# A change to a kernel

A Trainium2 kernel in raw Bass. Each change is traced through the code before it is run; then its result is given, and at the end why.

## The inputs

From the reference program:

~~~python
D_MODEL = 1024
BATCH = 1
SEQ = 512
DEPTH = 1
CHUNK = 64
MIX_WIDTH = D_MODEL
M_HEADS = 4
M_HEAD_DIM = 128
M_WIDTH = M_HEADS * M_HEAD_DIM
CONV_WIDTH = 4
A_HEADS = 4
A_HEAD_DIM = 128
A_WIDTH = A_HEADS * A_HEAD_DIM
IDX_HEADS = 4
IDX_DIM = 64
TOPK_KEYS_MAX = 256
Q_BLOCK = 128
ROPE_THETA = 500000.0
ROPE_FRACTION_DIV = 4
N_EXPERTS = 64
N_GROUPS = 8
TOPK_GROUPS = 4
TOPK_EXPERTS = 8
D_EXPERT = 256
D_SHARED = 256
ROUTE_SCALE = 2.5
EXPERT_BLOCK = 512
NORM_EPS = 1e-6
STAB_INIT = -1e30
SPLIT_SIZES = (M_WIDTH, M_WIDTH, M_WIDTH, M_WIDTH, M_HEADS, M_HEADS, A_WIDTH, A_HEAD_DIM, A_HEAD_DIM, IDX_HEADS * IDX_DIM, IDX_DIM, IDX_HEADS)
IN_DIM = 4 * M_WIDTH + 2 * M_HEADS + A_WIDTH + 2 * A_HEAD_DIM + IDX_HEADS * IDX_DIM + IDX_DIM + IDX_HEADS
kernel_name = "hymba_mlstm_dsa_moe_block"
_drawn_inputs = setup_inputs
def setup_inputs(seed: int = 0) -> dict:
    key = jax.random.key(seed)
    ks = jax.random.split(key, 32)
    L, D = DEPTH, D_MODEL
    def nrm(k, shape, scale):
        return jax.random.normal(k, shape, jnp.float32) * scale
    def gain(k, shape):
        return 1.0 + 0.02 * jax.random.normal(k, shape, jnp.float32)
    return {
        "x": nrm(ks[0], (BATCH, SEQ, D), 1.0),
        "c": nrm(ks[1], (BATCH, D), 1.0),
        "w_ada": nrm(ks[2], (L, D, 6 * D), 0.3 * D ** -0.5),
        "b_ada": nrm(ks[3], (L, 6 * D), 0.02),
        "g_mix_pre": gain(ks[4], (L, D)),
        "g_mix_post": gain(ks[5], (L, D)),
        "g_ffn_pre": gain(ks[6], (L, D)),
        "g_ffn_post": gain(ks[7], (L, D)),
        "w_in": nrm(ks[8], (L, D, IN_DIM), D ** -0.5),
        "conv_w": nrm(ks[9], (L, CONV_WIDTH, 2 * M_WIDTH), CONV_WIDTH ** -0.5),
        "conv_b": nrm(ks[10], (L, 2 * M_WIDTH), 0.02),
        "b_igate": nrm(ks[11], (L, M_HEADS), 0.1),
        "b_fgate": jnp.linspace(3.0, 6.0, M_HEADS, dtype=jnp.float32)[None, :] + nrm(ks[12], (L, M_HEADS), 0.02),
        "g_mlstm_head": gain(ks[13], (L, M_WIDTH)),
        "g_idx_k": gain(ks[14], (L, IDX_DIM)),
        "b_idx_k": nrm(ks[15], (L, IDX_DIM), 0.02),
        "w_out": nrm(ks[16], (L, MIX_WIDTH, D), MIX_WIDTH ** -0.5),
        "w_router": nrm(ks[17], (L, D, N_EXPERTS), D ** -0.5),
        "b_router": nrm(ks[18], (L, N_EXPERTS), 0.01),
        "w_exp_gate": nrm(ks[19], (L, N_EXPERTS, D, D_EXPERT), D ** -0.5),
        "w_exp_up": nrm(ks[20], (L, N_EXPERTS, D, D_EXPERT), D ** -0.5),
        "w_exp_down": nrm(ks[21], (L, N_EXPERTS, D_EXPERT, D), D_EXPERT ** -0.5),
        "w_sh_gate": nrm(ks[22], (L, D, D_SHARED), D ** -0.5),
        "w_sh_up": nrm(ks[23], (L, D, D_SHARED), D ** -0.5),
        "w_sh_down": nrm(ks[24], (L, D_SHARED, D), D_SHARED ** -0.5),
    }
def setup_inputs(seed=0):
    import zlib
    import numpy as np
    out = dict(_drawn_inputs(seed))
    spreads = {}
    factors = {'g_mix_pre': 4.184,
     'g_mix_post': 6.293,
     'g_ffn_pre': 2.804,
     'g_ffn_post': 8.0,
     'conv_b': 8.0,
     'b_igate': 8.0,
     'g_mlstm_head': 7.945,
     'g_idx_k': 6.413,
     'b_idx_k': 6.936}
    for name, (base, spread) in spreads.items():
        noise = np.random.default_rng([zlib.crc32(name.encode()), seed]).standard_normal(out[name].shape)
        drawn = base * np.exp(spread * noise) if base else spread * noise
        out[name] = __import__('jax').numpy.asarray(drawn.astype(out[name].dtype))
    for name, factor in factors.items():
        out[name] = (out[name] * factor).astype(out[name].dtype)
    return out
~~~

## The kernel

This version passes the check below. Parts that the changes do not touch are left out, as marked.

~~~python
from contextlib import ExitStack
import numpy as np
import concourse.bass as bass
from concourse import mybir
F32 = mybir.dt.float32
FR = mybir.dt.float32r
BF16 = mybir.dt.bfloat16
I32 = mybir.dt.int32
ALU = mybir.AluOpType
ACT = mybir.ActivationFunctionType
AX = mybir.AxisListType
P = 128
SEQ = 512
D = 1024
NT = SEQ // P
KC = D // P
# ... lines 17 to 24 left out
E_N = 64
# ... lines 26 to 35 left out
CAP = P
MAX_EXTRA = SEQ * 8 // CAP
STEPS = (SEQ - 1) // CAP
MEAN = SEQ * 8 // E_N
SIZES = [*range(MEAN - 16, CAP, 8), CAP]
# ... lines 41 to 54 left out
K_ID = 0
# ... lines 56 to 86 left out
    for half, at_cos, at_sin in ((ROT_A, K_COSA, K_SINA), (ROT_I, K_COSI, K_SINI)):
# ... lines 88 to 99 left out
SLOTS = 4
# ... lines 101 to 105 left out
LAST_ROW = [("last", 5, q) for q in range(4)]
ITEMS = [("nat", n, 0) for n in range(5)] + [("qk", n, 0) for n in range(QK_PIECES)] + [("nat", n, 0) for n in range(5, 8)]
# ... lines 108 to 110 left out
def stage_in(nc, A, G):
    with ExitStack() as own:
        def sb(name, shape, dt=F32):
            return own.enter_context(nc.sbuf_tensor(name, shape, dt))
        G.used, held = [], G.held[0]
# ... lines 116 to 118 left out
        k, nat, qkc, rows, maskb, cols, ps = G.k, G.nat, G.qkc, G.rows, G.maskb, G.cols, G.ps
        ident = k[:, K_ID:K_ID + P]
# ... lines 121 to 176 left out
        s_whi = sem("w_hi_ready")
# ... lines 178 to 183 left out
        s_zero = sem("conv_pad_zero")
# ... lines 185 to 192 left out
        s_sc = sem("indexer_summed")
# ... lines 194 to 200 left out
        freed, count = [], {"ada": 0, "row": 0, "last": 0}
# ... lines 202 to 236 left out
        def _(pool):
            step = Chain(pool, pch)
            nc.gpsimd.memset(rows[:, :, :], 0.0).then_inc(s_zero, 1)
            nc.gpsimd.memset(raw[:, :, 0:CONV - 1], 0.0).then_inc(s_zero, 1)
            def low_part(m):
                n = KC * width(ITEMS[m])
                pool.wait_ge(s_whi, m + 1)
# ... lines 244 to 275 left out
            for m in range(7, len(ITEMS)):
                low_part(m)
                if m - 7 < len(LAST_ROW):
                    pool.wait_ge(s_scaled, m - 6)
                    slot = place[LAST_ROW[m - 7]] % SLOTS
# ... lines 281 to 288 left out
        def _(act):
# ... lines 290 to 292 left out
            act.dma_start(bcol[:, :, :], A["b_ada"][0, 0:2 * D].rearrange("(s p c) -> p s c", s=2, c=KC)).then_inc(s_in, 16)
# ... lines 294 to 300 left out
            act.wait_ge(s_zero, 1)
            act.dma_start(rows[0:1, :, :], A["b_ada"][:, 2 * D:6 * D].rearrange("a (s d) -> a s d", s=4)).then_inc(s_bias, 16)
# ... lines 303 to 313 left out
            def high_part(m):
                n = KC * width(ITEMS[m])
                slot = arrived(act, ITEMS[m])
                if m >= 2:
                    act.wait_ge(s_nat, first[m - 1])
                nc.scalar.activation(whi[:, m % 2, 0:n], stage[:, slot, 0:n], ACT.Copy).then_inc(s_whi, 1)
# ... lines 320 to 346 left out
            for i in range(1, NT):
                for h in range(IH):
                    u = (i - 1) * IH + h
                    act.wait_ge(s_rel, u + 1)
                    if u >= 2:
                        act.wait_ge(s_sc, u - 1)
# ... lines 353 to 367 left out
            act.wait_ge(s_zero, 2)
            act.wait_ge(s_colsd, 1)
            act.wait_ge(s_sc, (NT - 1) * IH)
            for c in range(2 * HEADS):
# ... lines 372 to 378 left out
                if c % 2:
                    high_part(7 + c // 2)
                    q = c // 2
                    slot = arrived(act, LAST_ROW[q])
# ... lines 383 to 400 left out
        def _(dve):
            step = Chain(dve, dch)
            def modulation(piece, dst, s_done, n):
                _, s, q = piece
                slot = arrived(dve, piece)
# ... lines 406 to 417 left out
            for n, piece in enumerate(ADA):
                modulation(piece, acc[:, piece[1], :], s_ada_used, n)
                if n == 3:
# ... lines 421 to 423 left out
                    nc.vector.tensor_scalar(ss[:, NT:2 * NT], ss[:, 0:NT], 1.0 / D, EPS, ALU.mult, ALU.add).then_inc(s_ms, 1)
# ... lines 425 to 461 left out
            for i in range(1, NT):
                w = P * (i + 1)
                sc = maskb[:, i, 0:w]
                for h in range(IH):
                    u = (i - 1) * IH + h
                    dve.wait_ge(s_relu, u + 1)
                    if h:
                        dve.wait_ge(s_sc, u)
                        nc.vector.scalar_tensor_tensor(sc, relu[:, u % 2, 0:w], iwS[:, i, h:h + 1], sc,
                                                       ALU.mult, ALU.add).then_inc(s_sc, 1)
                    else:
                        nc.vector.tensor_scalar(sc, relu[:, u % 2, 0:w], iwS[:, i, h:h + 1], None, ALU.mult).then_inc(s_sc, 1)
# ... lines 474 to 485 left out
            dve.wait_ge(s_sc, (NT - 1) * IH)
# ... lines 487 to 504 left out
        def _(pe):
            pe.wait_ge(s_in, 16 * 8)
            nc.tensor.transpose(ps[:, 6, 0:44], colrows[:, :], ident[0:44, 0:44]).then_inc(s_cols, 1)
# ... lines 508 to 528 left out
            def project(m):
                kind, a, _ = ITEMS[m]
                w = width(ITEMS[m])
                pe.wait_ge(s_whi, m + 1)
# ... lines 533 to 582 left out
def stage_attention(nc, A, G):
    with ExitStack() as own:
        def sb(name, shape, dt=F32):
            return own.enter_context(nc.sbuf_tensor(name, shape, dt))
        G.last_used, G.used, held = G.used, [], G.held[1]
# ... lines 588 to 590 left out
        k, nat, qkc, rows, maskb, cols, ps = G.k, G.nat, G.qkc, G.rows, G.maskb, G.cols, G.ps
        catT, wout, arena = G.catT, G.wout, G.arena
        ident = k[:, K_ID:K_ID + P]
# ... lines 594 to 662 left out
        def _(sp):
            for n, name in enumerate(("g_mix_post", "g_ffn_pre", "g_ffn_post")):
                sp.dma_start(gains[:, n, :], A[name].broadcast_to([P, D])).then_inc(s_in, 16)
# ... lines 666 to 733 left out
        def _(dve):
# ... lines 735 to 828 left out
            def invert(u):
# ... lines 830 to 834 left out
                nc.vector.tensor_scalar(dinv[:, u % 2, :], ident, rinv[:, u % 2:u % 2 + 1], None, ALU.mult).then_inc(s_pn, 1)
# ... lines 836 to 961 left out
def stage_route(nc, A, G):
    with ExitStack() as own:
        def sb(name, shape, dt=F32):
            return own.enter_context(nc.sbuf_tensor(name, shape, dt))
        G.last_used = G.used
        def sem(name):
            return own.enter_context(nc.semaphore("route_" + name))
        k, rows, xt, ps, catT, wout = G.k, G.rows, G.xt, G.ps, G.catT, G.wout
        posm, gt = G.posm, G.gt
        ident = k[:, K_ID:K_ID + P]
# ... lines 972 to 1015 left out
        s_gu = sem("shared_gate_up")
# ... lines 1017 to 1027 left out
        def _(sp):
            sp.dma_start(xt[:, :, :], A["x"][0].rearrange("(i p) d -> p i d", p=P)).then_inc(s_xin, 16)
            sp.dma_start(br[:, :], A["b_router"].broadcast_to([P, E_N])).then_inc(s_in, 16)
# ... lines 1031 to 1035 left out
            for e in range(2):
                for m, name in enumerate(("w_exp_gate", "w_exp_up")):
                    sp.dma_start(G.w_gate_up[e][:, m], A[name][0, e].rearrange("(p c) f -> p c f", c=KC)).then_inc(G.s_wgu[e], 16)
            sp.dma_start(G.w_down[0], A["w_exp_down"][0, 0].rearrange("(f p) n -> p f n", p=P)).then_inc(G.s_wd[0], 16)
            for i in range(NT):
                sp.wait_ge(s_h2, i + 1)
                sp.dma_start(G.h2_rows[i * P:(i + 1) * P, :], h2n[:, i, :]).then_inc(s_hw, 16)
            sp.wait_ge(s_hw, 16 * NT)
            sp.wait_ge(s_h2T, 2 * NT)
            for m, name in enumerate(("w_exp_gate", "w_exp_up")):
                sp.dma_start(G.w_gate_up[2][:, m], A[name][0, 2].rearrange("(p c) f -> p c f", c=KC)).then_inc(G.s_wgu[2], 16)
# ... lines 1047 to 1053 left out
        def _(act):
# ... lines 1055 to 1078 left out
            nc.scalar.activation(sco[:, :, :], ps[:, 4, 0:NT * E_N].rearrange("p (i e) -> p i e", i=NT), ACT.Sigmoid).then_inc(s_sco, 1)
            for f in range(FC):
                act.wait_ge(s_gu, f + 1)
                nc.scalar.activation(sg[:, f, :], ps[:, f, :], ACT.Silu).then_inc(s_sg, 1)
        @block.vector
        def _(dve):
            step = Chain(dve, dch)
            def root(i, n):
                dve.wait_ge(s_sq, 2 * i + n + 1)
                nc.vector.tensor_scalar(ms[:, i, n:n + 1], ssq[:, i, n:n + 1], 1.0 / D, EPS, ALU.mult, ALU.add).then_inc(s_ms, 1)
# ... lines 1089 to 1094 left out
            for i in range(NT):
                root(i, 0)
                nc.vector.scalar_tensor_tensor(tmp, ps[:, 2 * i:2 * i + 2, :].rearrange("p a b -> p (a b)"), rt[:, i, 0:1],
                                               rows[:, 0, :], ALU.mult, ALU.mult).then_inc(s_yr, 1)
# ... lines 1099 to 1104 left out
                nc.vector.tensor_tensor(h2n[:, i, :], h2n[:, i, :], rows[:, 1, :], ALU.add).then_inc(s_h2, 1)
# ... lines 1106 to 1147 left out
            for n, at in enumerate((K_TOKH, K_TOKL)):
                for i in range(NT):
                    nc.vector.tensor_copy(gv[:, i, :, n], bc(k[:, at + i:at + i + 1], [P, E_N]))
# ... lines 1151 to 1155 left out
            pp = ps[:, 7, 0:NT * E_N].rearrange("p (i e) -> p i e", i=NT)
# ... lines 1157 to 1159 left out
            step(nc.vector.tensor_copy(n_e, ps[:, 7, NT * E_N:(NT + 1) * E_N]))
# ... lines 1161 to 1164 left out
            step(nc.vector.tensor_tensor_scan(cum, k[:, K_ONES:K_ONES + E_N], k_e, 0.0, ALU.mult, ALU.add))
# ... lines 1166 to 1171 left out
            step(nc.vector.tensor_scalar(diag[:, 0, :], ident, tab[:, 0:1], None, ALU.mult))
            nc.vector.tensor_scalar(diag[:, 1, :], ident, tab[:, 2:3], None, ALU.mult).then_inc(s_dg, 1)
# ... lines 1174 to 1179 left out
            nc.vector.tensor_copy(G.extra_tab[:, P:P + 1], cum[0:1, E_N - 1:E_N]).then_inc(s_tabd, 1)
            dve.wait_ge(s_tabd, 1)
        @block.tensor
        def _(pe):
            def project_out(i):
                for half in range(2):
                    for f in range(2 * HEADS):
                        ins = nc.tensor.matmul(ps[:, 2 * i + half, :], catT[:, f, i * P:(i + 1) * P],
                                               wout[:, f, 512 * half:512 * (half + 1)], start=f == 0, stop=f == 2 * HEADS - 1)
                ins.then_inc(s_y, 1)
            def turn(i):
                pe.wait_ge(s_h2, i + 1)
                for c in range(KC):
                    ins = nc.tensor.transpose(ps[:, 2 * i + c // 4, (c % 4) * P:(c % 4 + 1) * P], h2n[:, i, c:D:KC], ident)
                    if c % 4 == 3:
                        ins.then_inc(s_h2T, 1)
            def router(i):
                for c in range(KC):
                    ins = nc.tensor.matmul(ps[:, 4, i * E_N:(i + 1) * E_N], h2T[:, c, i * P:(i + 1) * P], wr[:, c, :],
# ... lines 1199 to 1201 left out
            def shared(f, m, t0, t1):
# ... lines 1203 to 1205 left out
                if m == 1 and t1 == SEQ:
                    ins.then_inc(s_gu, 1)
# ... lines 1208 to 1222 left out
            def places():
                pe.wait_ge(s_em, 1)
                for i in range(NT):
                    dst = ps[:, 7, i * E_N:(i + 1) * E_N]
# ... lines 1227 to 1229 left out
                for n in range(NT):
                    ins = nc.tensor.matmul(ps[:, 7, NT * E_N:(NT + 1) * E_N], ones, em[:, n, :], start=n == 0, stop=n == NT - 1)
                ins.then_inc(s_pos, 1)
            for m in range(2):
                shared(0, m, (NT - 1) * P, SEQ)
            shared(1, 0, 0, SEQ)
            places()
            shared(1, 1, 0, SEQ)
            pe.wait_ge(s_dg, 1)
            for n in range(2):
# ... lines 1240 to 1245 stand in the diff
        def sb(name, shape, dt=F32):
            return own.enter_context(nc.sbuf_tensor(name, shape, dt))
        def sem(name):
            return own.enter_context(nc.semaphore(name))
        k, ps, posm, gt = G.k, G.ps, G.posm, G.gt
        ident = k[:, K_ID:K_ID + P]
        wgu, wd = G.w_gate_up, G.w_down
        whi = sb("w_gate_up_hi", [P, 2, HALF, 2, DE], FR)
        wlo = sb("w_gate_up_lo", [P, 2, HALF, 2, DE], FR)
# ... lines 1255 to 1265 stand in the diff
        yb = sb("yb", [CAP, 2, D])
        ysh = [G.rows[:, 1, :], G.rows[:, 2, :], G.qkc[:, 4:6, :].rearrange("p c t -> p (c t)"),
               G.qkc[:, 6:8, :].rearrange("p c t -> p (c t)")]
        w_gate, w_up, w_down = A["w_exp_gate"][0], A["w_exp_up"][0], A["w_exp_down"][0]
        def load_gate_up(eng, e, slot, s_wgu):
            eng.dma_start(wgu[slot][:, 0], w_gate[e].rearrange("(p c) f -> p c f", c=KC)).then_inc(s_wgu, 16)
            eng.dma_start(wgu[slot][:, 1], w_up[e].rearrange("(p c) f -> p c f", c=KC)).then_inc(s_wgu, 16)
        def load_down(eng, e, slot, s_wd):
            eng.dma_start(wd[slot], w_down[e].rearrange("(f p) n -> p f n", p=P)).then_inc(s_wd, 16)
        def pick_rows(q, n, bank):
            q(nc.vector.tensor_reduce(found[:, n, :], ps[0:CAP, bank, 0:6].rearrange("p (a b) -> p a b", a=2), AX.X, ALU.add))
            f = found[:, n, 0:1]
# ... lines 1278 to 1288 stand in the diff
                return inner.enter_context(nc.semaphore(name))
            s_wgu, s_wd = G.s_wgu, G.s_wd
            dch = isem("dve_chain")
# ... lines 1292 to 1299 stand in the diff
            s_whi = isem("w_high_half")
            s_wlo = isem("w_low_half")
            s_gu = isem("gate_up_half_done")
            s_sg = isem("silu_done")
            s_u = isem("u_ready")
            s_ut = isem("u_transposed")
            s_uTd = isem("uT_copied")
            s_dn = isem("down_done")
            s_ya = isem("y_low_ready")
            s_yd = isem("y_high_ready")
            s_sc = isem("scattered")
            s_passed = isem("pool_waits_passed")
            s_zero = isem("xg_zero")
# ... lines 1313 to 1350 stand in the diff
                        move(sizes[0])
                        return
                    half = len(sizes) // 2
                    with pool.If(count > sizes[half - 1]):
                        by_size(count, sizes[half:], move)
                    with pool.Else():
                        by_size(count, sizes[:half], move)
# ... lines 1358 to 1397 stand in the diff
                    nc.scalar.activation(sg[:, :], ps[0:CAP, 2 + n % 2, 0:DE], ACT.Silu).then_inc(s_sg, 1)
                act.sem_inc(s_ya, 1)
                def store_shared(i):
                    act.wait_ge(s_sdn, i + 1)
                    nc.scalar.activation(ysh[i].rearrange("p (a b) -> p a b", a=2), ps[:, 4 + 2 * (i % 2):6 + 2 * (i % 2), :],
                                         ACT.Copy).then_inc(s_sdc, 1)
                    act.wait_ge(s_sdc, i + 1)
                    act.dma_start(G.y_rows[i * P:(i + 1) * P, :], ysh[i]).then_inc(s_yw, 16)
                high_half(0, 0, 0)
                high_half(0, 0, 1)
                store_shared(0)
                store_shared(1)
                store_shared(2)
                x_high(0, 0)
                store_shared(3)
                high_half(0, 1, 0)
                silu(0, 0)
# ... lines 1415 to 1421 stand in the diff
                        silu(t, n + 1)
                    if ahead(2):
                        x_high(t, n + 2)
                        high_half(t, n + 2, 1)
                    act.wait_ge(s_dn, e + 1)
                    act.wait_ge(s_sc, 16 * e + 16)
                    nc.scalar.activation(yb[:, n % 2, 0:512], ps[0:CAP, 4, :], ACT.Copy,
                                         scale=found[:, n, 1:2]).then_inc(s_ya, 1)
                turns(act, step)
            @block.vector
            def _(dve):
                LINKS = 2
                count = [0]
                def build_pick(e, slot):
                    for i in range(NT):
                        ins = nc.vector.tensor_scalar(pick[:, slot, i, :], k[:, K_IOTA:K_IOTA + CAP],
                                                      posm[:, bass.ds(NT * e + i, 1)], None, ALU.is_equal)
                    ins.then_inc(s_pick, 1)
                def read_found(e, n):
                    count[0] = 0
                    def q(ins):
                        count[0] += 1
                        ins.then_inc(dch, 1)
                        dve.wait_ge(dch, LINKS * e + count[0])
# ... lines 1446 to 1452 stand in the diff
                    dve.wait_ge(s_xhi, e + 1)
                    nc.vector.tensor_tensor(xlo[:, :, :], ps[:, 0:2, :].rearrange("p b (c t) -> p (b c) t", t=P)[:, :, 0:CAP],
                                            xhi[:, :, :].bitcast(F32), ALU.subtract).then_inc(s_xlo, 1)
                def multiply(e, slot):
                    dve.wait_ge(s_sg, e + 1)
                    nc.vector.tensor_tensor(u[:, :], sg[:, :], ps[0:CAP, 2 + slot, DE:2 * DE], ALU.mult).then_inc(s_u, 1)
                def copy_uT(e, slot):
                    dve.wait_ge(s_ut, e + 1)
                    nc.vector.tensor_copy(uT[:, slot], ps[:, 2 + slot, 0:FC * P].rearrange("p (f t) -> p f t", f=FC)[:, :, 0:CAP]
# ... lines 1462 to 1505 stand in the diff
                def find(e, slot):
                    pe.wait_ge(s_pick, e + 1)
                    for i in range(NT):
                        ins = nc.tensor.matmul(ps[0:CAP, 6 + slot, 0:6], pick[:, slot, i, :],
# ... lines 1510 to 1518 stand in the diff
                    for half in range(2):
                        pe.wait_ge(s_wlo, 2 * e + (half + 1))
                        for j, (xp, wp) in enumerate(((xhi, whi), (xlo, whi), (xhi, wlo))):
                            for c in range(HALF):
                                ins = nc.tensor.matmul(ps[0:CAP, 2 + slot, :], xp[:, HALF * half + c, :],
                                                       wp[:, half, c].rearrange("p m f -> p (m f)"),
                                                       start=half == 0 and j == 0 and c == 0, stop=half == 1 and j == 2 and c == HALF - 1)
                        ins.then_inc(s_gu, 1)
                def transpose_u(e, slot):
                    pe.wait_ge(s_u, e + 1)
                    for f in range(FC):
                        ins = nc.tensor.transpose(ps[:, 2 + slot, f * P:f * P + CAP], u[:, f * P:(f + 1) * P], ident[0:CAP, 0:CAP])
                    ins.then_inc(s_ut, 1)
                def shared_down(i):
                    if i >= 2:
                        pe.wait_ge(s_sdc, i - 1)
                    for half in range(2):
                        bank = 4 + 2 * (i % 2) + half
                        for f in range(FC):
                            ins = nc.tensor.matmul(ps[:, bank, :], G.u_shared[:, f, i * P:(i + 1) * P],
                                                   G.w_shared_down[:, f, 512 * half:512 * (half + 1)], start=f == 0, stop=f == FC - 1)
# ... lines 1540 to 1567 stand in the diff
                    for half in range(2):
                        for f in range(FC):
                            ins = nc.tensor.matmul(ps[0:CAP, 4 + half, :], uT[:, n % 2, f, :],
# ... lines 1571 to 1577 stand in the diff
                return inner.enter_context(nc.semaphore(name))
            xT = G.main[:, 0:KC * P].rearrange("p (o c t) -> p o c t", o=1, c=KC)
            sg = G.main[:, KC * P:(KC + FC) * P].rearrange("p (f t) -> p f t", f=FC)
            uT = G.main[:, (KC + FC) * P:(KC + 2 * FC) * P].rearrange("p (o f t) -> p o f t", o=1, f=FC)
            s_wgu, s_wd = isem("x_gate_up_landed"), isem("x_down_landed")
            dch = isem("dve_chain")
            s_pick, s_find, s_idx, s_g = isem("x_pick_built"), isem("x_rows_found"), isem("x_row_numbers"), isem("x_gathered")
            s_xp, s_xd, s_xa = isem("x_x_transposed"), isem("x_xT_low_copied"), isem("x_xT_high_copied")
            s_gu, s_sg, s_u, s_dn = isem("x_gate_up_done"), isem("x_silu_done"), isem("x_u_ready"), isem("x_down_done")
            s_ya, s_yd, s_sc = isem("x_y_low_ready"), isem("x_y_high_ready"), isem("x_scattered")
            s_added, s_passed = isem("x_tile_added"), isem("x_pool_waits_passed")
# ... lines 1589 to 1595 left out
            def expert_of(eng, j):
                return eng.value_load(G.extra_tab[0:1, bass.ds(j, 1)], min_val=0, max_val=E_N - 1)
            @block.sync
            def _(sp):
                def body(j):
                    sp.wait_ge(s_dn, j + 1)
                    e = expert_of(sp, j)
                    load_gate_up(sp, e, 0, s_wgu)
                    load_down(sp, e, 0, s_wd)
                sp.sem_inc(s_dn, 1)
                extra_tiles(sp, body)
            @block.gpsimd
            def _(pool):
                def body(j):
                    pool.wait_ge(s_idx, j + 1)
                    pool.sem_inc(s_passed, 1)
                    gather_rows(pool, 0, 0).then_inc(s_g, 16)
                    pool.wait_ge(s_ya, j + 1)
                    pool.wait_ge(s_yd, j + 1)
                    pool.sem_inc(s_passed, 1)
                    pool.indirect_dma_start(out=G.y_rows, out_offset=bass.IndirectOffsetOnAxis(ap=sidx[:, 0:1], axis=0),
                                            in_=yb[:, 0, :], in_offset=None, compute_op=ALU.add).then_inc(s_sc, 16)
                    pool.wait_ge(s_sc, 16 * j + 16)
                    pool.sem_inc(s_added, 1)
                pool.sem_inc(s_added, 1)
                extra_tiles(pool, body)
            @block.scalar
            def _(act):
                def body(j):
                    act.wait_ge(s_xp, j + 1)
                    nc.scalar.activation(xT[:, 0, 4:8, 0:CAP], ps[:, 1, :].rearrange("p (c t) -> p c t", c=4)[:, :, 0:CAP],
                                         ACT.Copy).then_inc(s_xa, 1)
                    act.wait_ge(s_gu, j + 1)
# ... lines 1629 to 1631 left out
                    nc.scalar.activation(yb[:, 0, 0:512], ps[0:CAP, 4, :], ACT.Copy, scale=found[:, 0, 1:2]).then_inc(s_ya, 1)
                extra_tiles(act, body)
            @block.vector
            def _(dve):
                def body(j):
                    e = expert_of(dve, j)
                    dve.wait_ge(s_added, j + 1)
                    for i in range(NT):
                        ins = nc.vector.tensor_scalar(pick[:, 0, i, :], k[:, K_IOTA:K_IOTA + CAP], G.extra_base[:, bass.ds(j, 1)],
                                                      posm[:, bass.ds(NT * e + i, 1)], ALU.add, ALU.is_equal)
                    ins.then_inc(s_pick, 1)
                    dve.wait_ge(s_find, j + 1)
                    count = [0]
                    def q(ins):
                        count[0] += 1
                        ins.then_inc(dch, 1)
                        dve.wait_ge(dch, 2 * j + count[0])
                    pick_rows(q, 0, 6).then_inc(s_idx, 1)
                    dve.wait_ge(s_xp, j + 1)
# ... lines 1651 to 1655 left out
                    nc.vector.tensor_scalar(yb[:, 0, 512:D], ps[0:CAP, 5, :], found[:, 0, 1:2], None, ALU.mult).then_inc(s_yd, 1)
                extra_tiles(dve, body)
            @block.tensor
            def _(pe):
                def body(j):
                    e = expert_of(pe, j)
                    pe.wait_ge(s_pick, j + 1)
                    for i in range(NT):
                        ins = nc.tensor.matmul(ps[0:CAP, 6, 0:6], pick[:, 0, i, :],
                                               gt[:, bass.ds(e, 1), i, :].rearrange("p o t -> p (o t)"), start=i == 0, stop=i == NT - 1)
# ... lines 1666 to 1672 stand in the diff
                    pe.wait_ge(s_xa, j + 1)
                    for m in range(2):
                        for f in range(FC):
                            at = (2 * m + f) * P
                            for c in range(KC):
                                ins = nc.tensor.matmul(ps[:, 2, at:at + CAP], wgu[0][:, m, c, f * P:(f + 1) * P], xT[:, 0, c, 0:CAP],
                                                       start=c == 0, stop=c == KC - 1)
                    ins.then_inc(s_gu, 1)
                    pe.wait_ge(s_wd, 16 * j + 16)
                    pe.wait_ge(s_u, j + 1)
                    for half in range(2):
                        for f in range(FC):
                            ins = nc.tensor.matmul(ps[0:CAP, 4 + half, :], uT[:, 0, f, 0:CAP], wd[0][:, f, 512 * half:512 * (half + 1)],
# ... lines 1686 to 1689 left out
def stage_final(nc, A, G):
    with ExitStack() as own:
        def sb(name, shape, dt=F32):
            return own.enter_context(nc.sbuf_tensor(name, shape, dt))
        def sem(name):
            return own.enter_context(nc.semaphore(name))
        xt, rows = G.xt, G.rows
        y = G.main[:, 0:NT * D].rearrange("p (i d) -> p i d", i=NT)
        sq = G.main[:, NT * D:(NT + 2) * D].rearrange("p (i d) -> p i d", i=2)
# ... lines 1699 to 1706 left out
        def _(sp):
            for i in range(NT):
                sp.dma_start(y[:, i, :], G.y_rows[i * P:(i + 1) * P, :]).then_inc(s_in[i], 16)
# ... lines 1710 to 1726 left out
        def _(dve):
            step = Chain(dve, dch)
            for i in range(NT):
                dve.wait_ge(s_sq, i + 1)
                nc.vector.tensor_scalar(ss[:, i:i + 1], ss[:, i:i + 1], 1.0 / D, EPS, ALU.mult, ALU.add).then_inc(s_ms, 1)
                dve.wait_ge(s_rt, i + 1)
                step(nc.vector.reciprocal(rt[:, i:i + 1], rt[:, i:i + 1]))
                ins = nc.vector.scalar_tensor_tensor(y[:, i, :], y[:, i, :], rt[:, i:i + 1], rows[:, 3, :], ALU.mult, ALU.mult)
# ... lines 1735 to 1741 left out
def build(nc, A, out):
    with ExitStack() as ctx:
        def sb(name, shape, dt=F32):
            return ctx.enter_context(nc.sbuf_tensor(name, shape, dt))
        G = Shared()
        G.ps = ctx.enter_context(nc.psum_tensor("ps", [P, 8, 512], F32))
        G.k = sb("consts", [P, K_W])
        G.gb = sb("gate_bias", [HEADS, 2])
        G.cols = sb("cols", [P, 44])
        G.rows = sb("rows", [P, 4, D])
        G.maskb = sb("maskb", [P, NT, SEQ])
        G.xt = sb("xt", [P, NT, D])
        G.s_roped = ctx.enter_context(nc.semaphore("attention_rotated"))
        G.s_wgu = [ctx.enter_context(nc.semaphore(f"gate_up_landed{n}")) for n in range(RING)]
        G.s_wd = [ctx.enter_context(nc.semaphore(f"down_landed{n}")) for n in range(2)]
        G.s_wout = ctx.enter_context(nc.semaphore("w_out_landed"))
        G.w_shared_down = G.maskb[:, :, :].rearrange("p i t -> p (i t)").rearrange("p (f n) -> p f n", f=FC)
        G.u_shared = G.rows[:, 0, :].rearrange("p (f t) -> p f t", f=FC)
        G.posm = sb("place_in_expert", [P, E_N * NT])
        G.gt = sb("token_and_gate", [P, E_N, NT, 6], BF16)
        G.extra_base = sb("extra_base", [P, P])
        G.count_tab = sb("expert_counts", [1, E_N], I32)
        G.extra_tab = sb("extra_tab", [1, P + 1], I32)
        G.h2_rows = nc.dram_tensor("h2_rows", (SEQ, D), F32, kind="Internal").ap()
        G.y_rows = nc.dram_tensor("y_rows", (SEQ + P, D), F32, kind="Internal").ap()
        G.out = out
        G.QKC = NT * NAT_W
        G.main = sb("main", [P, G.QKC + 2 * HEADS * SEQ])
        G.side = sb("side", [P, 10240])
        G.nat = G.main[:, 0:G.QKC].rearrange("p (i n) -> p i n", i=NT)
        G.qkc = G.main[:, G.QKC:].rearrange("p (c t) -> p c t", c=2 * HEADS)
        G.wout = G.side[:, 0:8192].rearrange("p (f n) -> p f n", f=2 * HEADS)
        G.w_gate_up = [t.rearrange("p (m c f) -> p m c f", m=2, c=KC)
                       for t in (G.side[:, 0:4096], G.side[:, 4096:8192], G.main[:, 0:4096], G.main[:, 4096:8192])]
        G.w_down = [t.rearrange("p (f n) -> p f n", f=FC) for t in (G.side[:, 8192:10240], G.main[:, G.QKC:G.QKC + 2048])]
        G.held = [ExitStack(), ExitStack()]
        stage_in(nc, A, G)
        with ExitStack() as middle:
            G.arena = middle.enter_context(nc.sbuf_tensor("arena", [P, 6144], F32))
            G.catT = middle.enter_context(nc.sbuf_tensor("catT", [P, 2 * HEADS, SEQ], F32))
# ... lines 1782 to 1789 left out
def kernel(**inputs):
# ... lines 1791 to 1796 left out
    out = nc.dram_tensor("out_y", (1, SEQ, D), F32, kind="ExternalOutput").ap()
    build(nc, A, out)
    return run_bass_kernel_spmd(nc, [arrays], core_ids=[0]).results[0]["out_y"]
~~~

## The check

Each version is built for the chip and then run in the instruction-level simulator with its race detector on. The run must end, and the outputs must be finite and agree with the reference within bounds. A version can fail by a data race, a semaphore race, a deadlock, NaN or inf, wrong values, a read of memory that it has not written, or a refusal by the build. The simulator fills memory that was never written with NaN and refuses most reads of bytes that still belong to an earlier tile.

## Change 1, to the kernel above

~~~diff
--- before.py
+++ after.py
@@ -1240,6 +1240,8 @@
                 ins = nc.tensor.matmul(ps[:, 6, n * P:(n + 1) * P], ones, diag[:, n, :], start=True, stop=True)
             ins.then_inc(s_tab, 1)
 RING = 4
+UNROLL = 8
+AHEAD = 4
 HALF = KC // 2
 def stage_experts(nc, A, G):
     with ExitStack() as own:
@@ -1255,11 +1257,11 @@
         xhi = sb("xT_hi", [P, KC, CAP], FR)
         xlo = sb("xT_lo", [P, KC, CAP], FR)
         pick = sb("pick", [P, 2, NT, CAP], BF16)
-        found = sb("found", [CAP, RING, 2])
-        sidx = sb("row_numbers", [CAP, RING], I32)
-        sidx2 = sb("scatter_rows", [CAP, 2], I32)
+        found = sb("found", [CAP, UNROLL, 2])
+        sidx = sb("row_numbers", [CAP, UNROLL], I32)
         pad = sb("pad", [CAP, 2])
-        xg = sb("xg", [CAP, 2, D])
+        xg3 = sb("xg", [CAP, RING - 1, D])
+        xg = [xg3[:, 0, :], xg3[:, 1, :], xg3[:, 2, :], G.main[:, 8192:8192 + D]]
         sg = sb("sg", [CAP, DE])
         u = sb("u", [CAP, DE])
         uT = sb("uT", [P, 2, FC, CAP])
@@ -1278,11 +1280,11 @@
             q(nc.vector.tensor_scalar(pad[:, 0:1], f, 0.0, k[0:CAP, K_PADROW:K_PADROW + 1], ALU.is_equal, ALU.mult))
             return nc.vector.scalar_tensor_tensor(sidx[:, n:n + 1], f, -1.0, pad[:, 0:1], ALU.add, ALU.add)
         def gather_rows(pool, slot, n, rows=CAP):
-            return pool.indirect_dma_start(out=xg[0:rows, slot, :], out_offset=None, in_=G.h2_rows,
+            return pool.indirect_dma_start(out=xg[slot][0:rows, :], out_offset=None, in_=G.h2_rows,
                                            in_offset=bass.IndirectOffsetOnAxis(ap=sidx[0:rows, n:n + 1], axis=0),
                                            bounds_check=SEQ - 1, oob_is_err=False)
-        def add_rows(pool, slot, rows=CAP):
-            return pool.indirect_dma_start(out=G.y_rows, out_offset=bass.IndirectOffsetOnAxis(ap=sidx2[0:rows, slot:slot + 1], axis=0),
+        def add_rows(pool, slot, n, rows=CAP):
+            return pool.indirect_dma_start(out=G.y_rows, out_offset=bass.IndirectOffsetOnAxis(ap=sidx[0:rows, n:n + 1], axis=0),
                                            in_=yb[0:rows, slot, :], in_offset=None, compute_op=ALU.add)
         with ExitStack() as inner:
             def isem(name):
@@ -1292,8 +1294,7 @@
             s_pick = isem("pick_built")
             s_find = isem("rows_found")
             s_idx = isem("row_numbers")
-            s_sidx = isem("scatter_rows_kept")
-            s_g = [isem(f"gathered{n}") for n in range(2)]
+            s_g = [isem(f"gathered{n}") for n in range(RING)]
             s_xp = isem("x_transposed")
             s_xhi = isem("x_high_parts")
             s_xlo = isem("x_low_parts")
@@ -1313,38 +1314,39 @@
             s_sdn = isem("shared_down_done")
             s_sdc = isem("shared_copied")
             s_yw = isem("shared_stored")
-            TURNS = E_N // RING
+            TURNS = E_N // UNROLL
             block = inner.enter_context(nc.Block())
             def turns(eng, step):
                 with eng.Fori(0, TURNS - 1) as t:
-                    for n in range(RING):
+                    for n in range(UNROLL):
                         step(t, n, lambda m: True)
-                for n in range(RING):
-                    step(TURNS - 1, n, lambda m, n=n: n + m < RING)
+                for n in range(UNROLL):
+                    step(TURNS - 1, n, lambda m, n=n: n + m < UNROLL)
             @block.sync
             def _(sp):
                 load_down(sp, 1, 1, s_wd[1])
                 load_gate_up(sp, 3, 3, s_wgu[3])
                 def step(t, n, ahead):
-                    e = RING * t + n
+                    e = UNROLL * t + n
                     if ahead(RING):
                         sp.wait_ge(s_wlo, 2 * e + 2)
-                        load_gate_up(sp, RING * t + (n + RING), n, s_wgu[n])
+                        load_gate_up(sp, UNROLL * t + (n + RING), n % RING, s_wgu[n % RING])
                     if ahead(2):
                         sp.wait_ge(s_dn, e + 1)
-                        load_down(sp, RING * t + (n + 2), n % 2, s_wd[n % 2])
+                        load_down(sp, UNROLL * t + (n + 2), n % 2, s_wd[n % 2])
                 turns(sp, step)
             @block.gpsimd
             def _(pool):
-                nc.gpsimd.memset(xg[:, :, :], 0.0).then_inc(s_zero, 1)
+                nc.gpsimd.memset(xg[0], 0.0).then_inc(s_zero, 1)
+                nc.gpsimd.memset(xg[1], 0.0).then_inc(s_zero, 1)
+                for n in range(AHEAD):
+                    pool.wait_ge(s_zero, n + 1)
+                    pool.wait_ge(s_idx, n + 1)
+                    gather_rows(pool, n, n).then_inc(s_g[n], 16)
+                    if n + 2 < AHEAD:
+                        nc.gpsimd.memset(xg[n + 2], 0.0).then_inc(s_zero, 1)
                 for n in range(2):
                     pool.dma_start(G.y_rows[SEQ + n * 64:SEQ + (n + 1) * 64, :], G.xt[0:64, 0, :]).then_inc(s_sc, 16)
-                pool.wait_ge(s_zero, 1)
-                for n in range(3):
-                    pool.wait_ge(s_idx, n + 1)
-                    if n == 2:
-                        pool.wait_ge(s_xp, 1)
-                    gather_rows(pool, n % 2, n).then_inc(s_g[n % 2], 16)
                 pool.wait_ge(s_yw, 16 * NT)
                 def by_size(count, sizes, move):
                     if len(sizes) == 1:
@@ -1358,40 +1360,39 @@
                 def count_of(e):
                     return pool.value_load(G.count_tab[0:1, bass.ds(e, 1)], min_val=0, max_val=SEQ)
                 def step(t, n, ahead):
-                    e = RING * t + n
-                    if ahead(3):
-                        pool.wait_ge(s_idx, e + 4)
-                        pool.wait_ge(s_xp, e + 2)
+                    e = UNROLL * t + n
+                    if ahead(AHEAD):
+                        pool.wait_ge(s_idx, e + AHEAD + 1)
+                        pool.wait_ge(s_xp, e + 1)
                         pool.sem_inc(s_passed, 1)
-                        count = count_of(e + 3)
-                        by_size(count, SIZES, lambda rows: gather_rows(pool, (n + 3) % 2, (n + 3) % RING, rows).then_inc(s_g[(n + 3) % 2], 16))
+                        count = count_of(e + AHEAD)
+                        by_size(count, SIZES, lambda rows: gather_rows(pool, n % RING, (n + AHEAD) % UNROLL, rows).then_inc(s_g[n % RING], 16))
                     pool.wait_ge(s_ya, e + 2)
                     pool.wait_ge(s_yd, e + 2)
-                    pool.wait_ge(s_sidx, e + 2)
                     pool.wait_ge(s_sc, 16 * e + 32)
                     pool.sem_inc(s_passed, 1)
                     count = count_of(e)
-                    by_size(count, SIZES, lambda rows: add_rows(pool, n % 2, rows).then_inc(s_sc, 16))
+                    by_size(count, SIZES, lambda rows: add_rows(pool, n % 2, n, rows).then_inc(s_sc, 16))
                 turns(pool, step)
                 pool.wait_ge(s_sc, 16 * E_N + 32)
             @block.scalar
             def _(act):
                 def high_half(t, n, half):
                     if half == 0:
-                        act.wait_ge(s_wgu[n % RING], 32 * (t + n // RING) + 32)
+                        act.wait_ge(s_wgu[n % RING], 32 * (UNROLL // RING * t + n // RING) + 32)
                     if not (isinstance(t, int) and t == 0 and n == 0):
-                        act.wait_ge(s_gu, 2 * (RING * t + n) + (half - 1))
+                        act.wait_ge(s_gu, 2 * (UNROLL * t + n) + (half - 1))
                     nc.scalar.activation(whi[:, half], wgu[n % RING][:, :, HALF * half:HALF * (half + 1), :]
                                          .rearrange("p m c f -> p c m f"), ACT.Copy).then_inc(s_whi, 1)
                 def x_high(t, n):
-                    e = RING * t + n
+                    e = UNROLL * t + n
                     act.wait_ge(s_xp, e + 1)
                     if not (isinstance(t, int) and t == 0 and n == 0):
                         act.wait_ge(s_gu, 2 * e)
                     nc.scalar.activation(xhi[:, :, :], ps[:, 0:2, :].rearrange("p b (c t) -> p (b c) t", t=P)[:, :, 0:CAP],
                                          ACT.Copy).then_inc(s_xhi, 1)
                 def silu(t, n):
-                    e = RING * t + n
+                    e = UNROLL * t + n
                     act.wait_ge(s_gu, 2 * e + 2)
                     if not (isinstance(t, int) and t == 0 and n == 0):
                         act.wait_ge(s_u, e)
@@ -1415,7 +1416,7 @@
                 x_high(0, 1)
                 high_half(0, 1, 1)
                 def step(t, n, ahead):
-                    e = RING * t + n
+                    e = UNROLL * t + n
                     if ahead(2):
                         high_half(t, n + 2, 0)
                     if ahead(1):
@@ -1446,7 +1447,7 @@
                     dve.wait_ge(s_find, e + 1)
                     pick_rows(q, n, 6 + n % 2).then_inc(s_idx, 1)
                 def low_half(t, n, half):
-                    dve.wait_ge(s_whi, 2 * (RING * t + n) + (half + 1))
+                    dve.wait_ge(s_whi, 2 * (UNROLL * t + n) + (half + 1))
                     src = wgu[n % RING][:, :, HALF * half:HALF * (half + 1), :].rearrange("p m c f -> p c m f")
                     nc.vector.tensor_tensor(wlo[:, half], src, whi[:, half].bitcast(F32), ALU.subtract).then_inc(s_wlo, 1)
                 def x_low(e):
@@ -1462,44 +1463,41 @@
                                           ).then_inc(s_uTd, 1)
                 dve.sem_inc(s_uTd, 1)
                 dve.sem_inc(s_yd, 1)
-                dve.sem_inc(s_sidx, 1)
                 build_pick(0, 0)
                 build_pick(1, 1)
                 read_found(0, 0)
                 read_found(1, 1)
                 build_pick(2, 0)
+                build_pick(3, 1)
+                read_found(2, 2)
+                read_found(3, 3)
                 low_half(0, 0, 0)
                 low_half(0, 0, 1)
+                build_pick(4, 0)
                 x_low(0)
                 low_half(0, 1, 0)
-                read_found(2, 2)
                 multiply(0, 0)
                 x_low(1)
                 low_half(0, 1, 1)
-                build_pick(3, 1)
                 copy_uT(0, 0)
                 def step(t, n, ahead):
-                    e = RING * t + n
+                    e = UNROLL * t + n
                     if ahead(2):
                         low_half(t, n + 2, 0)
-                    if ahead(3):
-                        dve.wait_ge(s_ya, e + 1)
-                        dve.wait_ge(s_yd, e + 1)
-                        dve.wait_ge(s_sidx, e + 1)
-                        read_found(RING * t + (n + 3), (n + 3) % RING)
+                    if ahead(AHEAD):
+                        read_found(UNROLL * t + (n + AHEAD), (n + AHEAD) % UNROLL)
                     if ahead(1):
-                        multiply(RING * t + (n + 1), (n + 1) % 2)
+                        multiply(UNROLL * t + (n + 1), (n + 1) % 2)
                     if ahead(2):
-                        x_low(RING * t + (n + 2))
+                        x_low(UNROLL * t + (n + 2))
                         low_half(t, n + 2, 1)
-                    if ahead(4):
-                        build_pick(RING * t + (n + 4), n % 2)
+                    if ahead(AHEAD + 1):
+                        build_pick(UNROLL * t + (n + AHEAD + 1), (n + AHEAD + 1) % 2)
                     dve.wait_ge(s_dn, e + 1)
                     dve.wait_ge(s_sc, 16 * e + 16)
-                    nc.vector.tensor_copy(sidx2[:, n % 2:n % 2 + 1], sidx[:, n:n + 1]).then_inc(s_sidx, 1)
                     nc.vector.tensor_scalar(yb[:, n % 2, 512:D], ps[0:CAP, 5, :], found[:, n, 1:2], None, ALU.mult).then_inc(s_yd, 1)
                     if ahead(1):
-                        copy_uT(RING * t + (n + 1), (n + 1) % 2)
+                        copy_uT(UNROLL * t + (n + 1), (n + 1) % 2)
                 turns(dve, step)
             @block.tensor
             def _(pe):
@@ -1510,9 +1508,9 @@
                                                gt[:, bass.ds(e, 1), i, :].rearrange("p o t -> p (o t)"), start=i == 0, stop=i == NT - 1)
                     ins.then_inc(s_find, 1)
                 def transpose_x(t, n):
-                    pe.wait_ge(s_g[n % 2], 16 * ((RING // 2) * t + (n // 2 + 1)))
+                    pe.wait_ge(s_g[n % RING], 16 * ((UNROLL // RING) * t + (n // RING + 1)))
                     for c in range(KC):
-                        ins = nc.tensor.transpose(ps[:, c // 4, (c % 4) * P:(c % 4) * P + CAP], xg[:, n % 2, c:D:KC], ident[0:CAP, 0:CAP])
+                        ins = nc.tensor.transpose(ps[:, c // 4, (c % 4) * P:(c % 4) * P + CAP], xg[n % RING][:, c:D:KC], ident[0:CAP, 0:CAP])
                     ins.then_inc(s_xp, 1)
                 def gate_up(e, slot):
                     pe.wait_ge(s_xlo, e + 1)
@@ -1540,28 +1538,30 @@
                     ins.then_inc(s_sdn, 1)
                 find(0, 0)
                 find(1, 1)
+                pe.wait_ge(s_idx, 2)
+                find(2, 0)
+                find(3, 1)
                 shared_down(0)
-                pe.wait_ge(s_idx, 2)
+                pe.wait_ge(s_idx, 4)
                 shared_down(1)
                 shared_down(2)
                 transpose_x(0, 0)
                 shared_down(3)
                 gate_up(0, 0)
                 pe.wait_ge(s_sdc, NT)
-                find(2, 0)
                 transpose_x(0, 1)
                 transpose_u(0, 0)
                 def step(t, n, ahead):
-                    e = RING * t + n
+                    e = UNROLL * t + n
                     if ahead(1):
                         pe.wait_ge(s_uTd, e + 1)
-                        gate_up(RING * t + (n + 1), (n + 1) % 2)
-                    if ahead(3):
-                        pe.wait_ge(s_idx, e + 2)
-                        find(RING * t + (n + 3), (n + 3) % 2)
+                        gate_up(UNROLL * t + (n + 1), (n + 1) % 2)
+                    if ahead(AHEAD):
+                        pe.wait_ge(s_idx, e + AHEAD - 1)
+                        find(UNROLL * t + (n + AHEAD), (n + AHEAD) % 2)
                     if ahead(2):
                         transpose_x(t, n + 2)
-                    pe.wait_ge(s_wd[n % 2], 16 * ((RING // 2) * t + (n // 2 + 1)))
+                    pe.wait_ge(s_wd[n % 2], 16 * ((UNROLL // 2) * t + (n // 2 + 1)))
                     pe.wait_ge(s_uTd, e + 2)
                     pe.wait_ge(s_ya, e + 1)
                     pe.wait_ge(s_yd, e + 1)
@@ -1571,7 +1571,7 @@
                                                    wd[n % 2][:, f, 512 * half:512 * (half + 1)], start=f == 0, stop=f == FC - 1)
                     ins.then_inc(s_dn, 1)
                     if ahead(1):
-                        transpose_u(RING * t + (n + 1), (n + 1) % 2)
+                        transpose_u(UNROLL * t + (n + 1), (n + 1) % 2)
                 turns(pe, step)
         with ExitStack() as inner:
             def isem(name):
@@ -1666,7 +1666,7 @@
                     ins.then_inc(s_find, 1)
                     pe.wait_ge(s_g, 16 * j + 16)
                     for c in range(KC):
-                        ins = nc.tensor.transpose(ps[:, c // 4, (c % 4) * P:(c % 4) * P + CAP], xg[:, 0, c:D:KC], ident[0:CAP, 0:CAP])
+                        ins = nc.tensor.transpose(ps[:, c // 4, (c % 4) * P:(c % 4) * P + CAP], xg[0][:, c:D:KC], ident[0:CAP, 0:CAP])
                     ins.then_inc(s_xp, 1)
                     pe.wait_ge(s_wgu, 32 * j + 32)
                     pe.wait_ge(s_xd, j + 1)
~~~

### Trace

**1. Hunks in order.**
- Constants: `UNROLL = 8` and `AHEAD = 4` are added.
- Buffers: `found` and `sidx` go from 4 to 8 slots and `sidx2` goes. `xg` becomes four views, three in `xg3` and one at `G.main[:, 8192:8192 + D]`.
- `gather_rows` takes `xg[slot]`. `add_rows` reads `sidx[:, n]`.
- Semaphores: `s_sidx` goes, `s_g` becomes four.
- `turns`: 8 turns of 8 steps. Sync indices follow.
- Pool: per-slot memsets, four prologue gathers, then gathers 4 ahead.
- ACT: index arithmetic only.
- DVE: `read_found` 4 ahead, `build_pick` 5 ahead, the `sidx2` copy goes.
- PE: `find` 4 ahead, `transpose_x` on four slots, changed wait values. The extra-tile stage uses `xg[0]`.

**2. Ring counts.** `TURNS = 64 // 8 = 8`.
- `high_half` waits `32 * (2*t + n//4) + 32`. For t=0 n=5 that is 64, the second pair of loads into slot 1. For t=3 n=6 (expert 30) it is 32*7+32 = 256, and slot 2 has had experts 2, 6, ..., 30, eight pairs. For t=7 n=7 it is 512, sixteen pairs. These agree.
- `s_wd[n % 2]` waits `16 * (4*t + n//2 + 1)`. Expert 63 gives 16*32, and the odd slot has 32 loads.
- `transpose_x(t, n+2)` at n=7 has index 9: slot 1, value 16*(2t+3). Expert 8t+9 is number 2t+3 in slot 1.

**3. Semaphore reuse on `s_g`.** Could two gathers in flight fill one count? Gather e+4 goes to `s_g[n % RING]` after `pool.wait_ge(s_xp, e + 1)`. That transpose ran only after the full count for gather e, so no two share a semaphore. The same wait orders the overwrite of slot e%4 behind its reader.

**4. Zeroing order.** Memsets 0 and 1 give `s_zero` 1 and 2. At n=0 the wait is 1, then xg[2] is cleared (3). At n=1 the wait is 2, then xg[3] is cleared (4). At n=2 and 3 the waits are 3 and 4. Pool alone increments the semaphore, and value n+1 requires memsets 0..n. Each gather follows its own clear.

**5. `sidx` and `found` without the copy.** `read_found(e+4)` writes slot (n+4)%8, last used by expert e-4. DVE passed `s_sc >= 16*e` at step e-1. With 32 from the pad-row stores, that is e-2 scatters, experts 0..e-3, so scatter e-4 has finished with its row numbers. The ACT scaling of e-4 is behind `s_dn >= e`, since down(e-1) waited `s_ya >= e`, which with the preset covers scalings 0..e-2. The removed waits are covered.

**6. Banks 6 and 7, and pick.** The prologue has find 0, 1, then `s_idx >= 2`, find 2, 3, then `s_idx >= 4` before `shared_down(1)` takes banks 6 and 7. Steady state: find e+4 overwrites the bank of e+2, whose reader is number e+3, and the wait is `e + AHEAD - 1` = e+3. `build_pick(4, 0)` follows `read_found(3, 3)`, which waited `s_find >= 4`. `build_pick(e+5)` follows the wait `s_find >= e+5`, so find e+3 has left the slot.

**7. Deadlock.** The DVE prologue builds picks 0..3 and reads 0..3, and PE issues find 0..3 with waits only on picks and `s_idx >= 2`. Pool's four gathers need `s_idx` up to 4. In step e, `read_found(e+4)` needs find e+4, which follows `gate_up(e+1)`. Its low parts come from DVE step e-1, or from the prologue for e=0. Pool step e then waits `s_idx >= e+5`. Gather e+2, which PE needs now, was issued two steps earlier. At n=4 of the last turn `ahead(4)` and `ahead(5)` are false on every engine alike. No cycle closes.

**8. `yb` and stale rows.** Slot n%2 is rewritten after `s_sc >= 16e+16`, so after scatter e-2. A short gather leaves finite earlier rows in `xg`, since all four slots were cleared.

**9. The new view in `G.main`.** Who owns columns 8192..9215? `w_gate_up[3]` ends at 8192, so it is clear of the view. The next tenant is `G.w_down[1]`, at `G.main[:, G.QKC:G.QKC + 2048]`, with `G.QKC = NT * NAT_W`. After it, `ysh[2]` and `ysh[3]` sit at QKC+2048 to QKC+4096. The view is free only if QKC >= 9216, that is `NAT_W >= 2304`.

The line defining `NAT_W` is left out. The input sizes bound what `nat` needs. IN_DIM = 2048 + 8 + 512 + 256 + 256 + 64 + 4 = 3148. The mLSTM q and k columns, 1024 of them, match the 2*HEADS chunks of `qkc`. That leaves 2124 natural columns, so QKC = 8496. Then `xg[3]` covers 8192..9215 and `w_down[1]` covers 8496..10543: 720 shared columns in every partition. Only padding of at least 180 columns per row tile would separate them, and no printed line shows any.

**10. Is the overlap ordered?** Sync's first instruction is `load_down(sp, 1, 1, s_wd[1])`, with no wait. Pool does `nc.gpsimd.memset(xg[n + 2], 0.0)` at n=1, behind only `s_zero` and `s_idx`, then gathers expert 3 there. Nothing in Pool waits for `s_wd[1]`, and Sync does not wait for `s_zero`. Both write columns 8496..9215, unordered. Later, `load_down(e+2)` for odd e waits for `s_dn`, which does not cover every gather into slot 3. Besides the race, expert 1's down weights would be mixed with token rows.

**11. Space.** `xg3` adds 4096 bytes and the tables a few dozen. `K_W` is unseen, so the total cannot be formed. Placing the fourth slot in `G.main` suggests that space was short.

**12. Weighing.** Counts, banks, row-number slots and deadlock all close. The doubtful access is `xg[3]`. With 2124 natural columns it lies over `w_down[1]`, and the first meeting is the unwaited weight load against Pool's memset or gather, an unordered pair on every schedule. The race should be reported before any wrong value is compared. The remaining doubt is the hidden `NAT_W`: padding to 2304 would make the version pass. The forecast is a data race.

Verdict before the run: it fails with a data race (chance of passing: 33 in 100).

### Result

The version failed with a data race.

~~~text
RaceCondition: Single-core race (core 0)
WRITE(main) without proper synchronization with prior op WRITE(main) that updates down_landed1 to 16, but this WRITE only waited on down_landed1 >= 0. The prior op is SDMA packets on HWDGE queue of SP (qSPDynamicHW) engines 0,1,2,3,4,5,6,7,8,9,10,11,12,13,14,15 (#59 on engine 0).
Prior Instruction I-3581 :  SP DMACopy out=[dt.float32@main_set+8496:[[12592, 128], [1024, 2], [1, 1024]]] in=[dt.float32@in_w_exp_down_set+262144:[[1024, 128], [131072, 2], [1, 1024]]] queue=qSPDynamicHW mode=Copy oob_is_err=True cce_op=AluOpType.bypass single_packet=False ant_dge_precooked=True  update:S[down_landed1]+=16
Current Instruction I-3766 :  PL Memset out=[dt.float32@main_set+8192:[[12592, 128], [1, 1024]]] mode=Const constant=0  update:S[xg_zero]++1
~~~

## Trying a fix

Steps 9 and 10 found this. Prior I-3581 is SP's unwaited expert 1 load at `main_set+8496`; current I-3766 is Pool's `xg[3]` memset at 8192. A repair needs a free span: `ysh[3]`, after `s_yw` reaches 64, adds no space.

~~~diff
--- before.py
+++ after.py
@@ -1262,5 +1262,5 @@
         pad = sb("pad", [CAP, 2])
         xg3 = sb("xg", [CAP, RING - 1, D])
-        xg = [xg3[:, 0, :], xg3[:, 1, :], xg3[:, 2, :], G.main[:, 8192:8192 + D]]
+        xg = [xg3[:, 0, :], xg3[:, 1, :], xg3[:, 2, :], G.main[:, G.QKC + 3 * D:G.QKC + 4 * D]]
         sg = sb("sg", [CAP, DE])
         u = sb("u", [CAP, DE])
@@ -1341,8 +1341,11 @@
                 nc.gpsimd.memset(xg[1], 0.0).then_inc(s_zero, 1)
                 for n in range(AHEAD):
+                    if n == RING - 1:
+                        pool.wait_ge(s_yw, 16 * NT)
+                        nc.gpsimd.memset(xg[n], 0.0).then_inc(s_zero, 1)
                     pool.wait_ge(s_zero, n + 1)
                     pool.wait_ge(s_idx, n + 1)
                     gather_rows(pool, n, n).then_inc(s_g[n], 16)
-                    if n + 2 < AHEAD:
+                    if n + 2 < RING - 1:
                         nc.gpsimd.memset(xg[n + 2], 0.0).then_inc(s_zero, 1)
                 for n in range(2):
~~~

The view moves to columns 11568 to 12591, beyond `w_down[1]`, and its clear follows all four stores. `s_zero` still reaches 4 before gather 3. The new wait closes no cycle: `store_shared(3)` needs only gather 0, issued earlier, and expert 3 is transposed after the shared part. Space is unchanged. The remaining risk is the eight-step loop, which the first fault may have hidden, so passing is likelier than not. Chance of passing: 77 in 100.

The patched version failed with a semaphore race.

~~~text
SemaphoreRace: Activation (I-6369) waits for semaphore $242 scattered >= 16, which can be met by Pool (I-3778) (incremented it to 16) and also by Pool (I-3779) (incremented it to 32): on hardware the wait may pass after either.
~~~

### A second try, on top of the first

The race on `main` is gone; a fault it hid now shows, also made by change 1. The two pad-row stores, I-3778 and I-3779, each add 16 to `s_sc`. ACT's step 0 waits `16 * e + 16`, that is 16, as does DVE's. Change 1 moved the stores behind the gathers. Down(0) may precede either store, so `s_dn` orders neither increment before the wait. Issued back to back, the stores have no wait between them, so either increment can meet 16. A repair must order the second increment after the first. A Pool wait for 16 between the stores does that for both waiters; raising the step 0 waits would need a patch in two engines. From there each scatter already waits for all earlier increments, by `16 * e + 32`.

~~~diff
--- before.py
+++ after.py
@@ -1350,4 +1350,6 @@
                         nc.gpsimd.memset(xg[n + 2], 0.0).then_inc(s_zero, 1)
                 for n in range(2):
+                    if n == 1:
+                        pool.wait_ge(s_sc, 16)
                     pool.dma_start(G.y_rows[SEQ + n * 64:SEQ + (n + 1) * 64, :], G.xt[0:64, 0, :]).then_inc(s_sc, 16)
                 pool.wait_ge(s_yw, 16 * NT)
~~~

Only the first store can meet 16 now, and every later increment on `s_sc` is ordered after those that an earlier wait counted. The new wait depends on a store that Pool has already issued, so it cannot deadlock, and all totals stay the same. What remains is the possibility of another fault further into the eight-step loop; its counts and slot reuse close when traced, so a pass is likely. Chance of passing: 83 in 100.

The patched version passed the check.

The pass confirms the two patches together; the patched version was not run on a chip. They cure both faults: `xg[3]` shares no columns with `w_down[1]`, and the second pad-row store is issued after the first has counted. Given up is the overlap of gather 3 and the pad-row stores with the shared stores, and of the two pad-row stores with each other. The second try's "A repair must order the second increment after the first" is too strict: raising both step 0 waits to 32 (not run), or putting the pad-row stores back ahead of the gathers, would also remove the second fault. The first try named the eight-step loop as the remaining risk, but the second fault came from stores that Pool issues before that loop.

## Why change 1 failed

The Trainium skill's DMA page gives the first rule: a DMA's data is known to have landed only after a wait for its full semaphore count. Before the change `xg` was a tensor of its own, so it shared no bytes with the weight load.

The second rule, for equal increments such as these: one that a wait did not count must be ordered before the wait or after it, or after the increments it counted. Before the change, the pad-row stores stood ahead of the gathers that down(0) needs.

A chip would be harmed by the first fault. By the code, zeros and token rows share bytes with expert weights, and a wait on the load alone would still let the memset and gather spoil them (not run). The second fault spoils no bytes by the code: at step 0 no scatter has yet read `yb`, and scatter 0 waits for 32. The second patch makes the count certain, as the check asks, and guards no data there.

The trace in hindsight. Steps 9 and 10 decided the first fault. Step 9 rested on the left-out `NAT_W` line and inferred it from the input widths. The printed offset 8496 settles that doubt and rules out the padding held open in step 12.

The second fault was missed. Step 1's Pool entry leaves out that the pad-row stores move behind the gathers. Step 5 counted "32 from the pad-row stores" in `s_sc`, but no step asked whether the step 0 wait for 16 could tell the two stores apart once they moved behind the gathers. Step 12's "Counts, banks, row-number slots and deadlock all close" left that order out, and its remark that padding "would make the version pass" is false: the race on `s_sc` does not depend on `NAT_W`.

The patched version keeps the counts, banks and row-number slots of steps 2, 5 and 6, which fits their closing.

To carry over. When a change adds a buffer as a slice of a shared arena, compute the column ranges of every other view of that arena that is in use at the same time, deriving an unprinted offset from the input widths, and check that accesses to shared columns are ordered and that neither tenant overwrites what the other still needs. When it moves instructions that raise a shared semaphore by equal amounts, check again that every increment a wait does not count is ordered before that wait or after it, or after the increments that it counted.
